# A change to a kernel

A Trainium2 kernel in raw Bass. Each change is traced through the code before it is run; then its result is given, and at the end why.

## The inputs

From the reference program:

~~~python
D_MODEL = 1024
BATCH = 1
SEQ = 128
DEPTH = 2
DEC_BATCH = 1
DEC_SEQ = 512
PAST_LEN = 128
GRID_W = 64
Q_BLOCK = 128
EPS = 1e-6
ROPE_THETA = 10000.0
H_A = 4
DH_A = 32
H_B = 4
DH_B = 64
WIN_R = 8
WIN_C = 16
H_C = 4
Q_LORA = 256
KV_LORA = 128
NOPE_C = 32
ROPE_C = 32
DV_C = 64
CONV_CH = 256
CONV_K = 31
N_BRANCH = 4
N_GROUPS = 4
EXPERTS_PER_GROUP = 4
N_EXPERTS = 16
TOP_K = 2
D_EXPERT = 256
A_QK = H_A * 2 * DH_A
A_V = H_A * 2 * DH_A
B_W = H_B * DH_B
IN_SIZES = (A_QK, A_QK, A_V, B_W, B_W, B_W, Q_LORA, KV_LORA, ROPE_C, 2 * CONV_CH)
IN_COLS = 2 * A_QK + A_V + 3 * B_W + Q_LORA + KV_LORA + ROPE_C + 2 * CONV_CH
kernel_name = 'hybrid_diffusion_prefix_step'
~~~

The reference program's inputs, by name, type and shape:

~~~text
x_prompt: float32 [1, 128, 1024]
x_sample: float32 [1, 512, 1024]
cache_a_k: float32 [1, 2, 128, 4, 64]
cache_a_v: float32 [1, 2, 128, 4, 64]
cache_b_k: float32 [1, 2, 128, 4, 64]
cache_b_v: float32 [1, 2, 128, 4, 64]
cache_c_kv: float32 [1, 2, 128, 128]
cache_c_krope: float32 [1, 2, 128, 32]
c: float32 [1, 1024]
c_ctx: float32 [1024]
norm1_g: float32 [2, 1024]
norm2_g: float32 [2, 1024]
w_ada: float32 [2, 1024, 6144]
b_ada: float32 [2, 6144]
w_in: float32 [2, 1024, 2464]
a_lambda: float32 [2, 4, 32]
a_subln_g: float32 [2, 64]
a_wo: float32 [2, 256, 1024]
b_rpb: float32 [2, 4, 15, 31]
b_wo: float32 [2, 256, 1024]
c_q_norm_g: float32 [2, 256]
c_kv_norm_g: float32 [2, 128]
c_wuq: float32 [2, 256, 256]
c_wukv: float32 [2, 128, 384]
c_wo: float32 [2, 256, 1024]
d_conv_w: float32 [2, 31, 256]
d_conv_b: float32 [2, 256]
d_ln_g: float32 [2, 256]
d_ln_b: float32 [2, 256]
d_wo: float32 [2, 256, 1024]
w_gate: float32 [2, 1024, 4096]
b_gate: float32 [2, 4096]
w_out: float32 [2, 1024, 1024]
moe_w_group: float32 [2, 1024, 4]
moe_b_group: float32 [2, 4]
moe_w_expert: float32 [2, 1024, 16]
moe_b_expert: float32 [2, 16]
moe_w1: float32 [2, 16, 1024, 512]
moe_w2: float32 [2, 16, 256, 1024]
final_norm_g: float32 [1024]
~~~

## The kernel

This version passes the check below. Parts that the changes do not touch are left out, as marked.

~~~python
import math
from contextlib import ExitStack
import concourse.bass as bass
import numpy as np
from concourse import mybir
F32 = mybir.dt.float32
F16 = mybir.dt.float16
BF16 = mybir.dt.bfloat16
I32 = mybir.dt.int32
ALU = mybir.AluOpType
ACT = mybir.ActivationFunctionType
AX_X = mybir.AxisListType.X
ds = bass.ds
P = 128
# ... lines 15 to 17 left out
CTX, LAT = 128, 512
TOK = CTX + LAT
TILES = TOK // P
EPS = 1e-6
GRID_W = 64
# ... lines 23 to 25 left out
HEADS = 4
# ... lines 27 to 45 left out
MAPS = 16
HDS = 12
class Signal:
    def __init__(self, sem, per_layer, before=0):
        self.sem, self.per_layer, self.before = sem, per_layer, before
    def __call__(self, layer, n):
        return self.sem, layer * self.per_layer + (self.before + n)
def build(nc, t):
    ctx = ExitStack()
    with ctx:
        def sb(name, shape, dt=F32):
            return ctx.enter_context(nc.sbuf_tensor(name, shape, dt))
        def sig(name, per_layer=0, before=0):
            return Signal(ctx.enter_context(nc.semaphore(name)), per_layer, before)
        xT = sb("xT", [P, KC, TOK])
        hpart = sb("hpart", [P, KC * TOK])
        hhi = hpart[:, 0:KC * TOK // 2].bitcast(F16).rearrange("p (k n) -> p k n", k=KC)
        hlo = hpart[:, KC * TOK // 2:KC * TOK].bitcast(F16).rearrange("p (k n) -> p k n", k=KC)
# ... lines 64 to 66 left out
        arena = sb("arena", [P, 23072])
        scratch = sb("scratch", [P, 4100])
        bias = sb("bias", [P, HEADS, 14, GRID_W])
        rsb = sb("rsb", [P, TOK])
        zhi = rsb[:, :].bitcast(F16).rearrange("p (c n) -> p c n", c=2)
        zlo = sb("zlo", [P, 2, TOK], F16)
        ident = sb("ident", [P, P])
# ... lines 74 to 81 left out
        rowg = sb("rowg", [P, 64 + 256 + 128])
# ... lines 83 to 92 left out
        stat = sb("stat", [P, 3, MAPS])
        cfa = sb("cfa", [P, 2, 4])
        cstat = sb("cstat", [P, 3, 10])
        ostat = sb("ostat", [P, 3, 4])
# ... lines 97 to 107 left out
        PS = ctx.enter_context(nc.psum_tensor("PS", [P, 4, 1024], F32))
        proj = arena[:, 0:TILES * TOKCOLS].rearrange("p (t n) -> p t n", t=TILES)
        AR = TILES * TOKCOLS * 2
        ab = arena[:, :].bitcast(F16)
        kThi = ab[:, AR:AR + 4608].rearrange("p (c k) -> p c k", c=6)
        kTlo = ab[:, AR + 4608:AR + 9216].rearrange("p (c k) -> p c k", c=6)
        vhi = ab[:, AR + 9216:AR + 13824].rearrange("p (c k) -> p c k", c=6)
        vlo = ab[:, AR + 13824:AR + 18432].rearrange("p (c k) -> p c k", c=6)
        qThi = ab[:, AR + 18432:AR + 22272].rearrange("p (c k) -> p c k", c=6)
        qTlo = ab[:, AR + 22272:AR + 26112].rearrange("p (c k) -> p c k", c=6)
        oThi = ab[:, 0:3840].rearrange("p (c k) -> p c k", c=6)
# ... lines 119 to 125 stand in the diff
        mlo = ab[:, AR + 21504:AR + 26624].rearrange("p (c k) -> p c k", c=KC)
        mwf = [wf[0][:, :], wf[1][:, :]] + [arena[:, 2048 * n:2048 * (n + 1)] for n in range(4)]
        mpt = [arena[:, 8192 + 1024 * n:8192 + 1024 * (n + 1)].bitcast(F16) for n in range(8)]
        mwhi = [whi[0][:, :], whi[1][:, :]] + mpt[0:4]
        mwlo = [wlo[0][:, :], wlo[1][:, :]] + mpt[4:8]
        htok = arena[:, 16384:16384 + TILES * D].rearrange("p (t n) -> p t n", t=TILES)
# ... lines 132 to 137 left out
        xtok = arena[:, 0:TILES * D].rearrange("p (t n) -> p t n", t=TILES)
        ytok = arena[:, 0:TILES * D].rearrange("p (t n) -> p t n", t=TILES)
# ... lines 140 to 156 left out
        ex = scratch[:, 0:2560].rearrange("p (s n) -> p s n", s=4)
        wmix = scratch[:, 2560:3840].rearrange("p (s n) -> p s n", s=2)
        osq = scratch[:, 3840:4096]
# ... lines 160 to 188 left out
        iota, before = rk[:, 0:P], rk[:, P:2 * P]
# ... lines 190 to 199 left out
        def pr(pair):
            return PS[:, pair, 384:1024]
        SEG = [(0, CTX), (CTX, TOK)]
        def bank(n, w=512):
            return PS[:, n // 2, 512 * (n % 2):512 * (n % 2) + w]
# ... lines 205 to 274 left out
        own_out = sig("own_out", 6 * 16)
        s_done = sig("s_done", TILES * MAPS)
        mx_ready = sig("mx_ready", TILES * MAPS)
        ex_ready = sig("ex_ready", TILES * MAPS)
        mix_ready = sig("mix_ready", TILES * 4)
        pt_done = sig("pt_done", TILES * HDS)
        pt_hi = sig("pt_hi", TILES * HDS)
        pt_ready = sig("pt_ready", TILES * HDS, 1)
        pv_done = sig("pv_done", TILES * HDS)
        rec_ready = sig("rec_ready", TILES * HDS)
        o_ready = sig("o_ready", TILES * HDS)
        ovar_ready = sig("ovar_ready", TILES)
        ostd_ready = sig("ostd_ready", TILES)
        on_ready = sig("on_ready", TILES)
        ot_done = sig("ot_done", TILES)
        ot_hi = sig("ot_hi", TILES)
        ot_ready = sig("ot_ready", TILES, 1)
# ... lines 292 to 333 left out
        def passes(pe, out, st_hi, st_lo, mv_hi, mv_lo, first, last):
            for n, (st, mv) in enumerate(((st_hi, mv_hi), (st_hi, mv_lo), (st_lo, mv_hi))):
                ins = pe.matmul(out, st, mv, start=first and n == 0, stop=last and n == 2)
            return ins
        def passes640(pe, pair, st_hi, st_lo, mv_hi, mv_lo, first, last):
            for n, (st, mv) in enumerate(((st_hi, mv_hi), (st_hi, mv_lo), (st_lo, mv_hi))):
                for a, b in SEG:
                    ins = pe.matmul(pr(pair)[:, a:b], st, mv[:, a:b], start=first and n == 0, stop=last and n == 2)
            return ins
        def loops(eng):
# ... lines 344 to 349 stand in the diff
        def _(sp):
            for dst, src in ((ident, t["k_ident"]),
                             (bandf, t["k_band"]), (crow[0:KC, :], t["c_ctx"].rearrange("(k p) -> k p", p=P)),
                             (crow[KC:2 * KC, :], t["c"].rearrange("b (k p) -> (b k) p", p=P)),
                             (crow[2 * KC:3 * KC, :], t["final_norm_g"].rearrange("(k p) -> k p", p=P)),
# ... lines 355 to 357 left out
            with sp.Fori(0, LAYERS) as l:
# ... lines 359 to 363 left out
                small = [
# ... lines 365 to 373 left out
                    (rowg[:, 0:64], t["a_subln_g"][ds(l, 1), :].partition_broadcast(P)),
                    (rowg[:, 64:320], t["c_q_norm_g"][ds(l, 1), :].partition_broadcast(P)),
                    (rowg[:, 320:448], t["c_kv_norm_g"][ds(l, 1), :].partition_broadcast(P)),
# ... lines 377 to 409 left out
                for c, (name, w) in enumerate((("cache_a_k", 256), ("cache_b_k", 256), ("cache_a_v", 256),
# ... lines 411 to 416 left out
                for name, a, n in (("new_a_k", 256, 256), ("new_a_v", C_AV, 256), ("new_b_k", 1024, 256),
# ... lines 418 to 420 left out
                    sp.dma_start(dst, proj[:, 0, a:a + n]).then_inc(own_out.sem, 16)
                sp.dma_start(t["new_c_kv"][:, ds(l, 1)].rearrange("b o s d -> (b o s) d"), proj[:, 0, C_CKV:C_CKR]
                             ).then_inc(own_out.sem, 16)
# ... lines 424 to 469 left out
            sp.wait_ge(*own_out(LAYERS - 1, 6 * 16))
# ... lines 471 to 476 left out
        def _(pe):
# ... lines 478 to 485 left out
            pe.transpose(PS[:, 1, 0:3 * KC], crow[:, :], ident[0:3 * KC, 0:3 * KC]).then_inc(cond_t.sem, 1)
# ... lines 487 to 494 left out
            with pe.Fori(0, LAYERS) as l:
# ... lines 496 to 501 left out
                pe.transpose(bank(6)[0:31, 168:228], rprow[:, :], ident[0:60, 0:60]).then_inc(par_t.sem, 1)
# ... lines 503 to 549 left out
                for (a, b), z0 in zip(SEG, (0, CTX + PAD)):
                    for c in range(2):
                        ins = pe.matmul(pr(0)[:, a:b], ones[:, :], zacc[:, c, z0:z0 + b - a], start=c == 0, stop=c == 1)
                ins.then_inc(mu_done.sem, 1)
                for c in range(2):
                    pe.wait_ge(*zsq_ready(l, c + 1))
                    for a, b in SEG:
                        ins = pe.matmul(pr(1)[:, a:b], ones[:, :], zsg[:, c, a:b], start=c == 0, stop=c == 1)
# ... lines 558 to 561 left out
                for n in range(TILES + 1):
# ... lines 563 to 568 left out
                    for c in range(4):
                        ins = pe.transpose(bank(4 + 2 * (n % 2))[:, c * P:(c + 1) * P], src[:, c * P:(c + 1) * P], ident[:, :])
                    ins.then_inc(ab_t.sem, 1)
                    if own:
                        if n >= 2:
                            pe.wait_ge(*ab_ready(l, 2 * n - 2))
                        for c in range(4):
                            ins = pe.transpose(bank(5 + 2 * (n % 2))[:, c * P:(c + 1) * P],
                                               proj[:, n, C_BQ + c * P:C_BQ + (c + 1) * P], ident[:, :])
# ... lines 578 to 581 left out
                    for c in range(0 if own else 2, 3):
                        src = cn[:, c * P:(c + 1) * P] if own else cache[:, 1024:1152]
                        ins = pe.transpose(bank(0)[:, c * P:(c + 1) * P], src, ident[:, :])
# ... lines 585 to 597 left out
                    for c in range(0 if own else 2, 4):
                        ins = pe.transpose(bank(3)[:, c * P:(c + 1) * P], qkc[:, c * P:(c + 1) * P], ident[:, :])
# ... lines 600 to 603 left out
                def score(ti, tile, m):
                    if ti or m >= 2:
                        pe.wait_ge(*ex_ready(l, ti * MAPS + m - 1))
                    if m < 8:
                        lo, n, c = 32 * (m % 4), 32, m // 4
                    else:
                        lo, n, c = 64 * (m % 2), 64, (m - 8) // 2 + 2
                    q = (slice(lo, lo + n), c, slice(tile * P, (tile + 1) * P))
                    for a, b in SEG if tile else SEG[:1]:
# ... lines 613 to 620 stand in the diff
                        src = wmix[:, hd % 2, :]
                    else:
# ... lines 623 to 629 stand in the diff
                    ins.then_inc(pt_done.sem, 1)
                def values(ti, tile, hd):
                    pe.wait_ge(*pt_ready(l, ti * HDS + hd + 1))
                    if ti or hd >= 2:
                        pe.wait_ge(*o_ready(l, ti * HDS + hd - 1))
                    kts = range(TILES) if tile else (5,)
                    for c, kt in enumerate(kts):
                        ins = passes(pe, bank(6 + hd % 2, 64), pthi[:, hd % 2, c * P:(c + 1) * P],
# ... lines 638 to 657 stand in the diff
                    for b in range(4):
                        pe.wait_ge(*w_lo(l, d2 * 4 + (V_GATE + b + 1)))
                        bhi = [oThi[:, 2 * b + k, :] if b < 3 else zhi[:, k, :] for k in range(2)]
                        blo = [oTlo[:, 2 * b + k, :] if b < 3 else zlo[:, k, :] for k in range(2)]
                        for c in range(2):
                            pe.wait_ge(*m_used(l, d2 * 8 + (2 * b + c - 1)))
# ... lines 664 to 686 left out
                for k in range(KC):
                    pe.wait_ge(*hf_ready(l, KC + k + 1))
                    for a, b in SEG:
                        ins = pe.matmul(pr(3)[0:20, a:b], wr[:, k, :], hf[:, k % 2, a:b], start=k == 0, stop=k == KC - 1)
                    if k >= 2:
                        pe.wait_ge(*htk_ready(l, k - 1))
                    for tile in range(TILES):
                        ins = pe.transpose(pr(k % 2)[:, tile * P:(tile + 1) * P], hf[:, k % 2, tile * P:(tile + 1) * P],
                                           ident[:, :])
                    ins.then_inc(hf_used.sem, 1)
                pe.wait_ge(*lg_ready(l, 1))
                for tile in range(TILES):
                    ins = pe.matmul(bank(4)[:, tile * 20:(tile + 1) * 20], lgT[:, tile * P:(tile + 1) * P],
                                    ident[0:20, 0:20], start=True, stop=True)
# ... lines 701 to 713 left out
                def turn_rows(c, j, ci, first=False):
# ... lines 715 to 717 left out
                    for k in range(KC):
                        ins = pe.transpose(PS[:, 0, k * P:(k + 1) * P], xg[j][:, k * P:(k + 1) * P], ident[:, :])
# ... lines 720 to 780 left out
        def _(act):
# ... lines 782 to 789 left out
            act.copy(schi[:, :, :], scf[:, :, :]).then_inc(cond_f.sem, 1)
            act.wait_ge(*x_odd(0, 2))
            def squares(l, n):
# ... lines 793 to 797 left out
                act.activation(rsb[:, :], rsb[:, :], ACT.Sqrt).then_inc(std_ready.sem, 1)
            def modulate(l, n):
                for k in range(KC):
# ... lines 801 to 803 left out
                    for s, (a, b) in enumerate(SEG):
                        ins = act.activation(hf[:, k % 2, a:b], tmp[:, k % 2, a:b], ACT.Identity,
                                             bias=ada[:, 24 * n + k, s:s + 1])
                    ins.then_inc(hf_ready.sem, 1)
            with act.Fori(0, LAYERS) as l:
                def high(v, j, dst=None, n=2048):
                    act.wait_ge(w_in[j].sem, l * (V_ALL // 2 * 16) + (v // 2 + 1) * 16)
                    act.copy(whi[j][:, 0:n] if dst is None else dst, wf[j][:, 0:n]).then_inc(w_hi.sem, 1)
                def high_at(i, v, j, step=2):
                    act.wait_ge(w_in[j].sem, l * (V_ALL // 2 * 16) + i * (8 * step) + (v // 2 + 1) * 16)
                    act.copy(whi[j][:, :], wf[j][:, :]).then_inc(w_hi.sem, 1)
                act.wait_ge(*params_in(l, 21 * 16))
                act.copy(wuhi[:, :], wuf[:, :]).then_inc(wu_hi.sem, 1)
                act.wait_ge(*lam_sum(l, 1))
                act.activation(lamt[:, 66:68], lamt[:, 64:66], ACT.Exp).then_inc(lam_exp.sem, 1)
# ... lines 819 to 829 left out
                for c in range(2):
                    act.wait_ge(*du_done(l, 3 + c))
                    act.activation(zsg[:, c, :], pr(2 + c), ACT.Sigmoid).then_inc(sig_ready.sem, 1)
                high(V_IN + 3, 1)
                for u in range(2, IN_UNITS):
                    n = 256 if u < IN_UNITS - 1 else 160
                    for tile in range(TILES):
                        g = (u - 2) * TILES + tile
                        act.wait_ge(*proj_done(l, g + 1))
                        act.copy(proj[:, tile, 256 * (u - 2):256 * (u - 2) + n], bank(g % 8, n)
# ... lines 840 to 846 left out
                act.activation(rsb[:, :], rsb[:, :], ACT.Sqrt).then_inc(zstd_ready.sem, 1)
                for c in range(2):
                    act.wait_ge(*zn_ready(l, c + 1))
                    act.activation(zs[:, c, :], zc[:, c, :], ACT.Silu, bias=pcol[:, PC_LB + c:PC_LB + c + 1],
# ... lines 851 to 853 left out
                for br, col in enumerate((C_AV, C_BV)):
                    act.copy(vhi[:, 1:5, 256 * br:256 * br + 256], proj[:, 1:5, col:col + 256])
                    act.copy(vhi[:, 5, 256 * br:256 * br + 256], proj[:, 0, col:col + 256])
                act.copy(vhi[:, 0, 0:512], cache[:, 512:1024]).then_inc(v_hi.sem, 1)
                act.wait_ge(*cv_var(l, 1))
                act.activation(cstat[:, 1, :], cstat[:, 0, :], ACT.Sqrt).then_inc(cv_std.sem, 1)
# ... lines 860 to 863 left out
                def turned(n, br, src, ready):
                    tk = slice(n * P, (n + 1) * P)
                    act.mul(qThi[:, 2 * br:2 * br + 2, tk], src[:, 0:256].rearrange("p (c n) -> p c n", c=2), SCALE[br])
                    act.copy(kThi[:, 2 * br:2 * br + 2, cols(n)], src[:, 256:512].rearrange("p (c n) -> p c n", c=2)
                             ).then_inc(ready.sem, 1)
                for n in range(TILES + 1):
# ... lines 870 to 874 left out
                    else:
                        act.wait_ge(*ab_t(l, 11))
                        act.copy(kThi[:, 0:4, cols(n)], bank(6).rearrange("p (c n) -> p c n", c=4)
# ... lines 878 to 882 left out
                    act.copy(cThi[:, lo:384], bank(0)[:, lo:384]).then_inc(cT_hi.sem, 1)
# ... lines 884 to 888 left out
                    if own:
                        act.copy(qkc[:, 0:256], bank(1, 256))
                    krope = proj[:, n, C_CKR:C_CKR + 32] if own else cache[:, 1152:1184]
                    qk = qkc[:, 256:512].rearrange("p (h n) -> p h n", h=4)
                    act.copy(qk[:, :, 0:32], kv[:, :, 0:32])
                    act.copy(qk[:, :, 32:64], krope.rearrange("p (o n) -> p o n", o=1).to_broadcast([P, 4, 32]))
                    act.copy(vhi[:, kt, 512:768].rearrange("p (h n) -> p h n", h=4), kv[:, :, 32:96]
                             ).then_inc(qkc_raw.sem, 1)
                    act.wait_ge(*c_t(l, n + 1))
                    if own:
                        turned(n, 2, bank(3), c_hi)
# ... lines 900 to 943 stand in the diff
                    high(V_GATE + j, j)
                with act.Fori(0, KC // 2) as d2:
                    for b in range(4):
                        for c in range(2):
                            act.wait_ge(*g_done(l, d2 * 8 + (2 * b + c + 1)))
                            act.wait_ge(*m_used(l, d2 * 8 + (2 * b + c - 1)))
                            act.activation(sg[:, c, :], pr(c), ACT.Sigmoid,
                                           bias=pcol[:, ds(d2 * 2 + (PC_BG + 8 * b + c), 1)]).then_inc(g_ready.sem, 1)
                        high_at(d2, V_GATE + 2 + b, b % 2, 4)
                    for c in range(2):
                        act.wait_ge(*m_ready(l, d2 * 2 + (c + 1)))
                        act.copy(mhi[:, ds(d2 * 2 + c, 1), :].rearrange("p o n -> p (o n)"), macc[:, c, :]
# ... lines 956 to 963 left out
                act.activation(ex5[:, :, :], ex5[:, :, :], ACT.Exp).then_inc(rexp_ready.sem, 1)
# ... lines 965 to 967 left out
                def part_high(c, j, ci, q, first=False):
# ... lines 969 to 971 left out
                    act.copy(mwhi[3 * j + q], mwf[3 * j + q]).then_inc(mw_hi.sem, 1)
                def rows_high(c, j, first=False):
# ... lines 974 to 976 left out
                    act.copy(hshi[j], PS[:, 0, :].rearrange("p (k n) -> p k n", k=KC)).then_inc(hs_hi.sem, 1)
# ... lines 978 to 982 left out
                def act_high(c, j, first=False):
# ... lines 984 to 986 left out
                    act.mul(athi[j], bank(4 + j, 256).rearrange("p (c n) -> p c n", c=2), A_SCALE
                            ).then_inc(at_hi.sem, 1)
                def rows_back(c, j, par, row):
# ... lines 990 to 992 left out
                    act.copy(ybuf[j], PS[:, 3, :]).then_inc(my_ready.sem, 1)
# ... lines 994 to 1023 left out
        def _(pool):
            with pool.Fori(0, LAYERS) as l:
                def low(count, j, dst=None, n=2048):
# ... lines 1027 to 1029 left out
                    pool.tensor_tensor(lo, wf[j][:, 0:n], hi, ALU.subtract).then_inc(w_lo.sem, 1)
# ... lines 1031 to 1076 left out
        def _(dve):
# ... lines 1078 to 1101 left out
            dve.tensor_copy(gfin[:, :], PS[:, 1, 2 * KC:3 * KC]).then_inc(cond_ready.sem, 1)
            def root(l, n):
                dve.wait_ge(*sq_used(l, KC * (n + 1)))
                dve.tensor_scalar(rsb[:, :], pr(2), 1.0 / D, EPS, ALU.mult, ALU.add).then_inc(var_ready.sem, 1)
# ... lines 1106 to 1132 left out
            def bc(ap, shape):
                return ap.to_broadcast(shape)
            with dve.Fori(0, LAYERS) as l:
# ... lines 1136 to 1157 left out
                dve.tensor_tensor(wulo[:, :], wuf[:, :], wuhi[:, :], ALU.subtract).then_inc(wu_ready.sem, 1)
# ... lines 1159 to 1162 left out
                nlam = lamt[:, 69:70]
# ... lines 1164 to 1217 left out
                dve.tensor_scalar(rsb[:, :], pr(1), 1.0 / CONV_CH, EPS, ALU.mult, ALU.add).then_inc(zvar_ready.sem, 1)
# ... lines 1219 to 1228 left out
                ins = dve.tensor_tensor(zlo[:, :, :], zs[:, :, :], zhi[:, :, :], ALU.subtract).then_inc(z_split.sem, 1)
# ... lines 1230 to 1252 left out
                def rotate(src, out, tile, heads):
# ... lines 1254 to 1256 left out
                    dve.tensor_tensor(r1, src, bc(c, [P, heads, 32]), ALU.mult)
                    for half in range(2):
                        for a in range(2):
                            o = 16 * a + 8 * half
                            i = 16 * a + 8 * (1 - half)
                            dve.tensor_tensor(r2[:, :, o:o + 8], src[:, :, i:i + 8],
                                              bc(sinb[:, tile - 1:tile, o:o + 8], [P, heads, 8]), ALU.mult)
# ... lines 1264 to 1268 left out
                def turned(n, br, src, ready):
                    tk = slice(n * P, (n + 1) * P)
                    b2 = slice(2 * br, 2 * br + 2)
                    dve.scalar_tensor_tensor(out=qTlo[:, b2, tk], in0=src[:, 0:256].rearrange("p (c n) -> p c n", c=2),
                                             scalar=SCALE[br], in1=qThi[:, b2, tk], op0=ALU.mult, op1=ALU.subtract)
                    dve.tensor_tensor(kTlo[:, b2, cols(n)], src[:, 256:512].rearrange("p (c n) -> p c n", c=2),
                                      kThi[:, b2, cols(n)], ALU.subtract).then_inc(ready.sem, 1)
                for n in range(TILES + 1):
# ... lines 1277 to 1284 left out
                    if own:
                        if n:
                            dve.wait_ge(*cn_t(l, n))
                        for a, b, r, g in ((0, 256, n, 64), (256, 384, 5 + n, 320)):
                            ins = dve.scalar_tensor_tensor(out=cn[:, a:b], in0=proj[:, n, C_CQ + a:C_CQ + b],
                                                           scalar=cstat[:, 2, r:r + 1], in1=rowg[:, g:g + b - a],
                                                           op0=ALU.mult, op1=ALU.mult)
                        if n == 0:
                            dve.drain()
                            ins = dve.scalar_tensor_tensor(out=proj[:, 0, C_CKV:C_CKR], in0=proj[:, 0, C_CKV:C_CKR],
                                                           scalar=cstat[:, 2, 5:6], in1=rowg[:, 320:448],
# ... lines 1296 to 1300 left out
                    else:
                        dve.nop().then_inc(cn_ready.sem, 1)
                        dve.wait_ge(*ab_hi(l, 11))
                        dve.tensor_tensor(kTlo[:, 0:4, cols(n)], bank(6).rearrange("p (c n) -> p c n", c=4),
                                          kThi[:, 0:4, cols(n)], ALU.subtract).then_inc(ab_ready.sem, 1)
                    dve.wait_ge(*cT_hi(l, n + 1))
                    lo = 0 if own else 256
                    dve.tensor_tensor(cTlo[:, lo:384], bank(0)[:, lo:384], cThi[:, lo:384], ALU.subtract
# ... lines 1309 to 1311 left out
                    dve.tensor_tensor(vlo[:, kt, 512:768].rearrange("p (h n) -> p h n", h=4),
                                      bank(2, 384).rearrange("p (h n) -> p h n", h=4)[:, :, 32:96],
                                      vhi[:, kt, 512:768].rearrange("p (h n) -> p h n", h=4), ALU.subtract
# ... lines 1315 to 1319 left out
                    else:
                        dve.nop().then_inc(qkc_ready.sem, 1)
                    dve.wait_ge(*c_hi(l, n + 1))
                    if own:
                        turned(n, 2, bank(3), c_ready)
# ... lines 1325 to 1385 stand in the diff
                            dve.drain()
                            dve.wait_ge(*b_done(l, d2 * 8 + (2 * b + c + 1)))
                            dve.wait_ge(*g_ready(l, d2 * 8 + (2 * b + c + 1)))
                            dst = mt[:, c, :] if b else macc[:, c, :]
                            dve.tensor_tensor(dst, pr(2 + c), sg[:, c, :], ALU.mult).then_inc(m_used.sem, 1)
# ... lines 1391 to 1395 left out
                    for c in range(2):
                        dve.wait_ge(*m_hi(l, d2 * 2 + (c + 1)))
                        dve.tensor_tensor(mlo[:, ds(d2 * 2 + c, 1), :].rearrange("p o n -> p (o n)"), macc[:, c, :],
                                          mhi[:, ds(d2 * 2 + c, 1), :].rearrange("p o n -> p (o n)"), ALU.subtract
                                          ).then_inc(m_split.sem, 1)
                def residual(k, pair, gate, ready):
                    for s, (a, b) in enumerate(SEG):
                        xk = xT[:, ds(k, 1), a:b].rearrange("p o n -> p (o n)")
                        ins = dve.scalar_tensor_tensor(out=xk, in0=pr(pair)[:, a:b],
# ... lines 1405 to 1415 left out
                dve.tensor_scalar(lgT, pr(3)[0:20, :], rbias[:, 0:1], None, ALU.add).then_inc(lg_ready.sem, 1)
# ... lines 1417 to 1419 left out
                def col(n, shape):
                    return bc(rcol[:, n, :].rearrange("p (t o) -> p t o", o=1), shape)
                T4 = [P, TILES, 4]
                def first_max(src, out, n):
                    dve.tensor_reduce(rcol[:, n, :], src, AX_X, ALU.max)
# ... lines 1425 to 1427 left out
                    dve.tensor_tensor(out, out, bc(tie[:, :].rearrange("p (o n) -> p o n", o=1), T4), ALU.mult)
                    dve.drain()
                    dve.tensor_reduce(rcol[:, 7, :], out, AX_X, ALU.max)
# ... lines 1431 to 1436 left out
                dve.tensor_tensor(ex5[:, :, 0:4], lg, col(0, T4), ALU.subtract)
                w16 = rw[:, :, 0:16].rearrange("p t (g e) -> p t g e", g=4)
                for g in range(4):
                    dve.tensor_tensor(rw[:, :, 4 * g:4 * g + 4], route[:, :, 4 + 4 * g:8 + 4 * g],
                                      bc(oh[:, :, g:g + 1], T4), ALU.mult)
                dve.drain()
                dve.tensor_reduce(sel, rw[:, :, 0:16].rearrange("p t (g e) -> p t e g", g=4), AX_X, ALU.add)
# ... lines 1444 to 1448 left out
                dve.tensor_tensor(ex5[:, :, 4], rcol[:, 2, :], rcol[:, 1, :], ALU.subtract).then_inc(rmax_ready.sem, 1)
                dve.wait_ge(*rexp_ready(l, 1))
                dve.tensor_reduce(rcol[:, 3, :], ex5[:, :, 0:4], AX_X, ALU.add)
# ... lines 1452 to 1455 left out
                dve.reciprocal(rcol[:, 3, :], rcol[:, 5, :])
# ... lines 1457 to 1539 left out
                def part_low(c, j, q):
                    dve.wait_ge(mw_hi.sem, b * 6 + (c * 3 + (q + 1)))
                    dve.tensor_tensor(mwlo[3 * j + q], mwf[3 * j + q], mwhi[3 * j + q], ALU.subtract).then_inc(mw_lo.sem, 1)
# ... lines 1543 to 1651 left out
~~~

## The check

Each version is built for the chip and then run in the instruction-level simulator with its race detector on. The run must end, and the outputs must be finite and agree with the reference within bounds. A version can fail by a data race, a semaphore race, a deadlock, NaN or inf, wrong values, a read of memory that it has not written, or a refusal by the build. The simulator fills memory that was never written with NaN and refuses most reads of bytes that still belong to an earlier tile.

## Change 1, to the kernel above

~~~diff
--- before.py
+++ after.py
@@ -119,7 +119,7 @@
         oTlo = ab[:, 3840:7680].rearrange("p (c k) -> p c k", c=6)
         pthi = ab[:, 7680:8960].rearrange("p (s k) -> p s k", s=2)
         ptlo = ab[:, 8960:10240].rearrange("p (s k) -> p s k", s=2)
-        otok = arena[:, 5120:5888]
+        otok = arena[:, 5120:6656].rearrange("p (s n) -> p s n", s=2)
         wohi = ab[:, AR:AR + 8192].rearrange("p (b c n) -> p b c n", b=4, c=2)
         wolo = ab[:, AR + 8192:AR + 16384].rearrange("p (b c n) -> p b c n", b=4, c=2)
         mhi = ab[:, AR + 16384:AR + 21504].rearrange("p (c k) -> p c k", c=KC)
@@ -344,6 +344,13 @@
             b, m, before = (eng.value_load(loopi[0:1, n:n + 1], min_val=0, max_val=LAYERS * (PAIRS + 1) if n != 1 else PAIRS)
                             for n in range(3))
             return b, m, before, b + before + 1
+        ORDER = (1, 2, 3, 4, 0)
+        HEADS_ALL = TILES * HDS
+        def head(g):
+            if not 0 <= g < HEADS_ALL:
+                return None
+            ti, hd = divmod(g, HDS)
+            return ti, ORDER[ti], hd, ((2 * hd, 2 * hd + 1) if hd < 4 else (hd + 4,))
         def keytile(tile):
             return tile if tile else 5
         @block.sync
@@ -613,8 +620,6 @@
                         k = (slice(lo, lo + n), c, slice(a, b) if tile else slice(TOK, TOK + P))
                         ins = passes(pe, pr(m % 2)[:, a:b], qThi[q], qTlo[q], kThi[k], kTlo[k], True, True)
                     ins.then_inc(s_done.sem, 1)
-                def maps(hd):
-                    return (2 * hd, 2 * hd + 1) if hd < 4 else (hd + 4,)
                 def turn(ti, tile, hd):
                     if hd < 4:
                         pe.wait_ge(*mix_ready(l, ti * 4 + hd + 1))
@@ -623,7 +628,7 @@
                         pe.wait_ge(*ex_ready(l, ti * MAPS + hd + 5))
                         src = ex[:, hd % 4, :]
                     pe.wait_ge(*pt_ready(l, ti * HDS + hd))
-                    if hd == 0:
+                    if ti and hd == 2:
                         pe.wait_ge(*ot_ready(l, ti))
                     for c in range(TILES if tile else 1):
                         ins = pe.transpose(pr(2)[:, c * P:(c + 1) * P], src[:, c * P:(c + 1) * P], ident[:, :])
@@ -638,20 +643,22 @@
                                      ptlo[:, hd % 2, c * P:(c + 1) * P], vhi[:, kt, hd * 64:(hd + 1) * 64],
                                      vlo[:, kt, hd * 64:(hd + 1) * 64], c == 0, c == len(kts) - 1)
                     ins.then_inc(pv_done.sem, 1)
-                for ti, tile in enumerate((1, 2, 3, 4, 0)):
-                    for step in range(HDS + 2):
-                        if step < HDS:
-                            for m in maps(step):
-                                score(ti, tile, m)
-                        if 1 <= step <= HDS:
-                            turn(ti, tile, step - 1)
-                        if step >= 2:
-                            values(ti, tile, step - 2)
-                    pe.wait_ge(*on_ready(l, ti + 1))
-                    pe.wait_ge(*pt_ready(l, (ti + 1) * HDS))
-                    for c in range(6):
-                        ins = pe.transpose(PS[:, 2, c * P:(c + 1) * P], otok[:, c * P:(c + 1) * P], ident[:, :])
-                    ins.then_inc(ot_done.sem, 1)
+                for g in range(-1, HEADS_ALL + 3):
+                    if head(g - 1):
+                        turn(*head(g - 1)[:3])
+                    if head(g + 1):
+                        for m in head(g + 1)[3]:
+                            score(*head(g + 1)[:2], m)
+                    if head(g - 2):
+                        values(*head(g - 2)[:3])
+                    if head(g - 3) and head(g - 3)[2] == HDS - 1:
+                        ti = head(g - 3)[0]
+                        pe.wait_ge(*o_ready(l, (ti + 1) * HDS))
+                        pe.wait_ge(*on_ready(l, ti + 1))
+                        pe.wait_ge(*pt_ready(l, min(g, HEADS_ALL)))
+                        for c in range(6):
+                            ins = pe.transpose(PS[:, 2, c * P:(c + 1) * P], otok[:, ti % 2, c * P:(c + 1) * P], ident[:, :])
+                        ins.then_inc(ot_done.sem, 1)
                 with pe.Fori(0, KC // 2) as d2:
                     pe.wait_ge(*ot_ready(l, TILES))
                     pe.wait_ge(*z_split(l, 1))
@@ -900,44 +907,47 @@
                     else:
                         act.copy(kThi[:, 4:6, cols(n)], bank(3)[:, 256:512].rearrange("p (c n) -> p c n", c=2)
                                  ).then_inc(c_hi.sem, 1)
-                for ti, tile in enumerate((1, 2, 3, 4, 0)):
-                    nk = TOK if tile else P
-                    for step in range(HDS + 2):
-                        if step < HDS:
-                            for m in ((2 * step, 2 * step + 1) if step < 4 else (step + 4,)):
-                                old = (m - 4) % MAPS
-                                oti = ti - (m < 4)
-                                if oti >= 0:
-                                    if old < 8:
-                                        act.wait_ge(*mix_ready(l, oti * 4 + old // 2 + 1))
-                                    else:
-                                        act.wait_ge(*pt_done(l, oti * HDS + old - 4 + 1))
-                                act.wait_ge(*mx_ready(l, ti * MAPS + m + 1))
-                                act.activation(ex[:, m % 4, 0:nk], pr(m % 2)[:, 0:nk], ACT.Exp,
-                                               bias=stat[:, 0, m:m + 1], accum_out=stat[:, 1, m:m + 1]
-                                               ).then_inc(ex_ready.sem, 1)
-                        if 1 <= step <= HDS:
-                            hd = step - 1
-                            act.wait_ge(*pt_done(l, ti * HDS + hd + 1))
-                            if ti or hd >= 2:
-                                act.wait_ge(*pv_done(l, ti * HDS + hd - 1))
-                            act.copy(pthi[:, hd % 2, 0:nk], pr(2)[:, 0:nk]).then_inc(pt_hi.sem, 1)
-                        if step >= 2:
-                            hd = step - 2
-                            m = 2 * hd if hd < 4 else hd + 4
-                            act.wait_ge(*pv_done(l, ti * HDS + hd + 1))
-                            act.wait_ge(*rec_ready(l, ti * HDS + hd + 1))
-                            if ti and hd == 0:
-                                act.wait_ge(*ot_done(l, ti))
-                            act.mul(otok[:, hd * 64:(hd + 1) * 64], bank(6 + hd % 2, 64), stat[:, 2, m:m + 1]
-                                    ).then_inc(o_ready.sem, 1)
-                    act.wait_ge(*ovar_ready(l, ti + 1))
-                    act.activation(ostat[:, 1, :], ostat[:, 0, :], ACT.Sqrt).then_inc(ostd_ready.sem, 1)
-                    act.wait_ge(*ot_done(l, ti + 1))
-                    if ti == 0:
-                        act.wait_ge(*own_out(l, 6 * 16))
-                    act.copy(oThi[:, :, tile * P:(tile + 1) * P], PS[:, 2, 0:768].rearrange("p (c n) -> p c n", c=6)
-                             ).then_inc(ot_hi.sem, 1)
+                for g in range(0, HEADS_ALL + 3):
+                    if head(g):
+                        ti, tile, hd, ms = head(g)
+                        nk = TOK if tile else P
+                        for m in ms:
+                            old = (m - 4) % MAPS
+                            oti = ti - (m < 4)
+                            if oti >= 0:
+                                if old < 8:
+                                    act.wait_ge(*mix_ready(l, oti * 4 + old // 2 + 1))
+                                else:
+                                    act.wait_ge(*pt_done(l, oti * HDS + old - 4 + 1))
+                            act.wait_ge(*mx_ready(l, ti * MAPS + m + 1))
+                            act.activation(ex[:, m % 4, 0:nk], pr(m % 2)[:, 0:nk], ACT.Exp,
+                                           bias=stat[:, 0, m:m + 1], accum_out=stat[:, 1, m:m + 1]
+                                           ).then_inc(ex_ready.sem, 1)
+                    if head(g - 1):
+                        ti, tile, hd, ms = head(g - 1)
+                        nk = TOK if tile else P
+                        act.wait_ge(*pt_done(l, g))
+                        if g >= 3:
+                            act.wait_ge(*pv_done(l, g - 2))
+                        act.copy(pthi[:, hd % 2, 0:nk], pr(2)[:, 0:nk]).then_inc(pt_hi.sem, 1)
+                    if head(g - 2):
+                        ti, tile, hd, ms = head(g - 2)
+                        act.wait_ge(*pv_done(l, g - 1))
+                        act.wait_ge(*rec_ready(l, g - 1))
+                        if ti >= 2 and hd == 0:
+                            act.wait_ge(*ot_done(l, ti - 1))
+                        act.mul(otok[:, ti % 2, hd * 64:(hd + 1) * 64], bank(6 + hd % 2, 64), stat[:, 2, ms[0]:ms[0] + 1]
+                                ).then_inc(o_ready.sem, 1)
+                    if head(g - 2) and head(g - 2)[2] == 6:
+                        act.wait_ge(*ovar_ready(l, head(g - 2)[0] + 1))
+                        act.activation(ostat[:, 1, :], ostat[:, 0, :], ACT.Sqrt).then_inc(ostd_ready.sem, 1)
+                    if head(g - 3) and head(g - 3)[2] == HDS - 1:
+                        ti, tile = head(g - 3)[:2]
+                        act.wait_ge(*ot_done(l, ti + 1))
+                        if ti == 0:
+                            act.wait_ge(*own_out(l, 6 * 16))
+                        act.copy(oThi[:, :, tile * P:(tile + 1) * P], PS[:, 2, 0:768].rearrange("p (c n) -> p c n", c=6)
+                                 ).then_inc(ot_hi.sem, 1)
                 for b in range(WO_UNITS):
                     high(V_WO + b, b % 2, dst=wohi[:, b, :, :].rearrange("p k n -> p (k n)"))
                 for j in range(2):
@@ -1325,61 +1335,70 @@
                     else:
                         dve.tensor_tensor(kTlo[:, 4:6, cols(n)], bank(3)[:, 256:512].rearrange("p (c n) -> p c n", c=2),
                                           kThi[:, 4:6, cols(n)], ALU.subtract).then_inc(c_ready.sem, 1)
-                for ti, tile in enumerate((1, 2, 3, 4, 0)):
-                    nk = TOK if tile else P
-                    for step in range(HDS + 2):
-                        if step < HDS:
-                            for m in ((2 * step, 2 * step + 1) if step < 4 else (step + 4,)):
-                                dve.wait_ge(*s_done(l, ti * MAPS + m + 1))
-                                if 8 <= m < 12 and tile:
-                                    s0 = 6 - 2 * (tile - 1)
-                                    dve.tensor_tensor(pr(m % 2)[:, CTX:TOK], pr(m % 2)[:, CTX:TOK],
-                                                      bias[:, m - 8, s0:s0 + 8, :].rearrange("p r c -> p (r c)"), ALU.add)
-                                    dve.drain()
-                                dve.tensor_reduce(stat[:, 0, m:m + 1], pr(m % 2)[:, 0:nk], AX_X, ALU.max, negate=True
-                                                  ).then_inc(mx_ready.sem, 1)
-                        if 1 <= step <= HDS:
-                            hd = step - 1
-                            dve.wait_ge(*pt_hi(l, ti * HDS + hd + 1))
-                            dve.tensor_tensor(ptlo[:, hd % 2, 0:nk], pr(2)[:, 0:nk], pthi[:, hd % 2, 0:nk], ALU.subtract
-                                              ).then_inc(pt_ready.sem, 1)
-                        if step < HDS:
-                            m = 2 * step if step < 4 else step + 4
-                            nm = 2 if step < 4 else 1
-                            dve.wait_ge(*ex_ready(l, ti * MAPS + m + nm))
-                            dve.reciprocal(stat[:, 2, m:m + nm], stat[:, 1, m:m + nm]).then_inc(rec_ready.sem, 1)
-                            if step < 4:
+                for g in range(-1, HEADS_ALL + 3):
+                    if head(g + 1):
+                        ti, tile, hd, ms = head(g + 1)
+                        nk = TOK if tile else P
+                        for m in ms:
+                            dve.wait_ge(*s_done(l, ti * MAPS + m + 1))
+                            if 8 <= m < 12 and tile:
+                                s0 = 6 - 2 * (tile - 1)
+                                dve.tensor_tensor(pr(m % 2)[:, CTX:TOK], pr(m % 2)[:, CTX:TOK],
+                                                  bias[:, m - 8, s0:s0 + 8, :].rearrange("p r c -> p (r c)"), ALU.add)
                                 dve.drain()
-                                dve.scalar_tensor_tensor(out=cfa[:, 0, step:step + 1], in0=stat[:, 1, m:m + 1],
-                                                         scalar=nlam, in1=stat[:, 2, m + 1:m + 2],
-                                                         op0=ALU.mult, op1=ALU.mult)
-                                dve.drain()
-                                if step >= 2:
-                                    dve.wait_ge(*pt_done(l, ti * HDS + step - 1))
-                                dve.scalar_tensor_tensor(out=wmix[:, step % 2, 0:nk], in0=ex[:, (m + 1) % 4, 0:nk],
-                                                         scalar=cfa[:, 0, step:step + 1], in1=ex[:, m % 4, 0:nk],
-                                                         op0=ALU.mult, op1=ALU.add).then_inc(mix_ready.sem, 1)
-                    dve.wait_ge(*o_ready(l, (ti + 1) * HDS))
-                    oa = otok[:, 0:256].rearrange("p (h n) -> p h n", h=4)
-                    dve.tensor_tensor(osq, otok[:, 0:256], otok[:, 0:256], ALU.mult)
-                    dve.drain()
-                    dve.tensor_reduce(ostat[:, 2, :], osq.rearrange("p (h n) -> p h n", h=4), AX_X, ALU.add)
-                    dve.drain()
-                    dve.tensor_scalar(ostat[:, 0, :], ostat[:, 2, :], 1.0 / 64, EPS, ALU.mult, ALU.add
-                                      ).then_inc(ovar_ready.sem, 1)
-                    dve.wait_ge(*ostd_ready(l, ti + 1))
-                    dve.reciprocal(ostat[:, 2, :], ostat[:, 1, :])
-                    dve.drain()
-                    dve.tensor_tensor(oa, oa, bc(ostat[:, 2, :].rearrange("p (h o) -> p h o", o=1), [P, 4, 64]), ALU.mult)
-                    dve.drain()
-                    dve.tensor_tensor(oa, oa, bc(rowg[:, 0:64].rearrange("p (o n) -> p o n", o=1), [P, 4, 64]), ALU.mult
-                                      ).then_inc(on_ready.sem, 1)
-                    dve.wait_ge(*ot_hi(l, ti + 1))
-                    if ti == 0:
-                        dve.wait_ge(*own_out(l, 6 * 16))
-                    dve.tensor_tensor(oTlo[:, :, tile * P:(tile + 1) * P],
-                                      PS[:, 2, 0:768].rearrange("p (c n) -> p c n", c=6),
-                                      oThi[:, :, tile * P:(tile + 1) * P], ALU.subtract).then_inc(ot_ready.sem, 1)
+                            dve.tensor_reduce(stat[:, 0, m:m + 1], pr(m % 2)[:, 0:nk], AX_X, ALU.max, negate=True
+                                              ).then_inc(mx_ready.sem, 1)
+                    if head(g - 1):
+                        ti, tile, hd, ms = head(g - 1)
+                        nk = TOK if tile else P
+                        dve.wait_ge(*pt_hi(l, g))
+                        dve.tensor_tensor(ptlo[:, hd % 2, 0:nk], pr(2)[:, 0:nk], pthi[:, hd % 2, 0:nk], ALU.subtract
+                                          ).then_inc(pt_ready.sem, 1)
+                    if head(g):
+                        ti, tile, hd, ms = head(g)
+                        nk = TOK if tile else P
+                        m, nm = ms[0], len(ms)
+                        dve.wait_ge(*ex_ready(l, ti * MAPS + m + nm))
+                        dve.reciprocal(stat[:, 2, m:m + nm], stat[:, 1, m:m + nm]).then_inc(rec_ready.sem, 1)
+                        if hd < 4:
+                            dve.drain()
+                            dve.scalar_tensor_tensor(out=cfa[:, 0, hd:hd + 1], in0=stat[:, 1, m:m + 1],
+                                                     scalar=nlam, in1=stat[:, 2, m + 1:m + 2],
+                                                     op0=ALU.mult, op1=ALU.mult)
+                            dve.drain()
+                            if hd >= 2:
+                                dve.wait_ge(*pt_done(l, ti * HDS + hd - 1))
+                            dve.scalar_tensor_tensor(out=wmix[:, hd % 2, 0:nk], in0=ex[:, (m + 1) % 4, 0:nk],
+                                                     scalar=cfa[:, 0, hd:hd + 1], in1=ex[:, m % 4, 0:nk],
+                                                     op0=ALU.mult, op1=ALU.add).then_inc(mix_ready.sem, 1)
+                    if head(g - 2) and head(g - 2)[2] in (5, 7):
+                        ti, _, hd, _ = head(g - 2)
+                        oa = otok[:, ti % 2, 0:256].rearrange("p (h n) -> p h n", h=4)
+                        if hd == 5:
+                            dve.wait_ge(*o_ready(l, ti * HDS + 4))
+                            dve.tensor_tensor(osq, otok[:, ti % 2, 0:256], otok[:, ti % 2, 0:256], ALU.mult)
+                            dve.drain()
+                            dve.tensor_reduce(ostat[:, 2, :], osq.rearrange("p (h n) -> p h n", h=4), AX_X, ALU.add)
+                            dve.drain()
+                            dve.tensor_scalar(ostat[:, 0, :], ostat[:, 2, :], 1.0 / 64, EPS, ALU.mult, ALU.add
+                                              ).then_inc(ovar_ready.sem, 1)
+                        else:
+                            dve.wait_ge(*ostd_ready(l, ti + 1))
+                            dve.reciprocal(ostat[:, 2, :], ostat[:, 1, :])
+                            dve.drain()
+                            dve.tensor_tensor(oa, oa, bc(ostat[:, 2, :].rearrange("p (h o) -> p h o", o=1), [P, 4, 64]),
+                                              ALU.mult)
+                            dve.drain()
+                            dve.tensor_tensor(oa, oa, bc(rowg[:, 0:64].rearrange("p (o n) -> p o n", o=1), [P, 4, 64]),
+                                              ALU.mult).then_inc(on_ready.sem, 1)
+                    if head(g - 3) and head(g - 3)[2] == HDS - 1:
+                        ti, tile = head(g - 3)[:2]
+                        dve.wait_ge(*ot_hi(l, ti + 1))
+                        if ti == 0:
+                            dve.wait_ge(*own_out(l, 6 * 16))
+                        dve.tensor_tensor(oTlo[:, :, tile * P:(tile + 1) * P],
+                                          PS[:, 2, 0:768].rearrange("p (c n) -> p c n", c=6),
+                                          oThi[:, :, tile * P:(tile + 1) * P], ALU.subtract).then_inc(ot_ready.sem, 1)
                 with dve.Fori(0, KC // 2) as d2:
                     for b in range(4):
                         for c in range(2):
~~~

### Trace

1. Hunks in order.
 - `otok` grows from arena 5120:5888 to 5120:6656, in two slots of 768.
 - `ORDER`, `HEADS_ALL` = 60 and `head(g)` are added; `maps` goes.
 - `turn` waits on `ot_ready` at `ti and hd == 2`, no longer at `hd == 0`.
 - The PE loop becomes one pipeline over g = -1..62: turn(g-1), score(g+1), values(g-2), and the otok transposes (into PS[:, 2, 0:768]) when head g-3 has hd 11.
 - ACT: exp(g), pthi(g-1), otok(g-2), Sqrt at hd 6 of g-2, oThi at g-3.
 - DVE: max(g+1), ptlo(g-1), reciprocal and mix(g), norm at hd 5 and 7 of g-2, oTlo at g-3.

2. Arena bytes. Token columns are IN_COLS - 512 = 2464 - 512 = 1952, so proj is 5*1952 = 9760 words and AR = 19520 halves. pthi and ptlo end at half 10240, word 5120, where otok starts. Slot 1 is 5888:6656, inside proj tile 3 (5856:7808). kThi starts at word 9760, so it is untouched. The own_out DMAs shown in full read proj tile 0, words 0:1952, clear of slot 1.

3. Can anything still read proj tile 3 when slot 1 is first written? That write is ACT's mul for g=12 (ti=1), issued at g=14 after `pv_done(l, 13)`. ACT and DVE did their cn, qkc and transpose work before the attention loop, and the score products need it. vlo of branches 0 and 1 is made in omitted lines; PE multiplies by vlo in every head, including the first twelve, before pv_done reaches 13. Slot 0 already touched tiles 2 and 3 at ti=0, tile 2 after only the first pv_done. The omitted DMA lines for `mwf` (words 6144:8192 for n=3) cannot be checked; nothing printed places them before the gate phase.

4. Slot reuse. ti=2 writes slot 0, last used by ti=0: `if ti >= 2 and hd == 0: act.wait_ge(*ot_done(l, ti - 1))` gives ot_done 1, the transposes of ti=0. ti=3 waits for 2, ti=4 for 3. Those transposes also follow on_ready, so DVE's in-place writes of `oa` are covered. Closed.

5. Score and exp. At PE g=-1 head 0 gives maps 0 and 1, with no wait. DVE g=-1 takes their maxima, ACT g=0 the exps. PE g=0 scores maps 2 and 3, waiting for ex_ready 1 and 2: met by ACT g=0. At the tile seam, PE g=11 scores head 12 (ti=1, m=0,1): ex_ready 15 and 16, maps 14 and 15 of heads 10 and 11, which ACT does at g=10 and 11. DVE g=11 then finds s_done. No cycle.

6. Does exp wait for something later in its own chain? Head 13 has m=2,3: old 14,15, oti=0, pt_done 11 and 12. The latter is turn(11), PE g=12, before PE g=13. Head 16 (m=8): old 4, mix of hd 2, head 14, DVE g=14. Both lie earlier than ACT's exp at that g. Closed.

7. Transposes into pr(2). turn(g-1) waits for mix_ready from DVE g-1, or ex_ready from ACT g-1, and for pt_ready count g-1, so ptlo of head g-2 is out; ptlo itself waits for pt_hi. ACT's pthi at g waits for pt_done g and, from g=3, pv_done g-2: slot (g-1)%2 last held head g-3. Twelve heads per tile is even, so hd%2 keeps alternating across the seam.

8. PS[:, 2] is shared by pr(2) (384:1024) and the otok transposes (0:768). Can they collide? At PE g=14: turn(13) (hd 1 of ti=1), score(15), values(12), then `pe.wait_ge(*pt_ready(l, min(g, HEADS_ALL)))`, count 14, so ptlo(13) has finished and its pthi before it. Transposes follow. turn(14) at g=15 has hd 2 and ti=1 and waits for ot_ready(l, 1), DVE's oTlo. So neither reader is overtaken, and banks 4 and 5 stay one engine at a time: ACT's copy follows ot_done, DVE's subtraction follows ot_hi, ACT's next pr(2) copy needs turn(14). For ti=4, g=62 gives min = 60, the full count.

9. Is the removed `ot_ready(l, 0)` wait needed? For ti=0 it meant l*5+1. In layer 1 that is layer 0's last oTlo, which PE already waited for through `pe.wait_ge(*ot_ready(l, TILES))`. In layer 0 it is one early increment, in omitted lines; turn(0) still waits for mix_ready, from a DVE instruction after all of DVE's bank 4 to 7 reads, which themselves follow ACT's hi copies. That orders pr(2) too.

10. Does the drain at the seam hang? PE g=14 needs o_ready 12 (ACT mul(11), g=13) and on_ready 1 (DVE at hd 7 of g-2, g=9). ACT g=14 needs exp(14), pt_done 14, pv_done 13 (PE g=14, before the transposes), then ot_done 1 and own_out. DVE g=14 does max(15), ptlo(13) and mix(14), then waits for ot_hi 1. PE g=15 waits for DVE's last. Every edge points earlier in g or earlier within g=14; the own_out DMAs read data ready before the loop.

11. Split norm. DVE g=7 (hd 5) waits for o_ready 4: heads 0..3 fill otok 0:256 of the slot. ACT's Sqrt is at g=8 with ovar_ready 1; DVE g=9 waits for ostd_ready 1. Meanwhile ACT writes columns 256 and up (hd 4+), disjoint from `oa`. Drains sit between osq, the reduce, the tensor_scalar, the reciprocal and the two products; the Trainium skill warns that a same-engine read after write is unsafe without something between. ostat[0] is rewritten only after ostd_ready, ostat[1] only after the next ovar_ready.

12. stat, cfa and wmix. `stat[:, 2, m]` of head 12 is written at DVE g=12; head 0's value was read by ACT at g=2, before the exp of head 12 that DVE waits for. stat[:, 0] and stat[:, 1] have the same distance of twelve heads. wmix slot 0 at g=12 was last read by turn(2); DVE has waited for pt_hi 12 by then. For hd 2, pt_done(ti*12+1) covers hd 0. cfa has its drain on both sides.

13. Values. values(g-2) waits for pt_ready g-1 (DVE g-1) and o_ready g-3 (head g-4, ACT g-2): bank 6+hd%2 is free. ACT's mul waits for pv_done g-1 and rec_ready g-1, head g-2. Banks 6 and 7 alternate, so PE and ACT are apart.

14. End of loop. values(59) falls at g=61, the transposes at g=62, and ACT's oThi copy waits for ot_done 5 before `high(V_WO + b, ...)` overwrites kThi and vhi. Totals per layer remain 80 s_done, 60 pt_ready, 5 ot_ready, matching the Signal strides. Operand shapes and engines are as before; no GpSimd access to PSUM is added.

15. Weighing. No printed line leaves a fault. The riskiest access is the otok transposes written into PS[:, 2] between turn(13) and turn(14), closed by `pt_ready(l, min(g, HEADS_ALL))` before and `if ti and hd == 2` after. The remaining doubt is in omitted users of arena 5888:6656. The forecast is a pass.

Verdict before the run: it passes the check (chance of passing: 89 in 100).

### Result

The version passed the check.

## Why change 1 passed

A near version failed with a data race:

~~~text
PsumBankConflict: PSUM bank conflict (core 0): Activation READ(PS) and the earlier PE WRITE(PS) both use PSUM bank 4, partitions 0-31, and nothing orders them: the earlier instruction is PE instruction #3111 and engine Activation is only synchronized with PE instructions through #3110.
Prior Instruction I-3235 :  PE Matmult wait:S[pt_ready]>=R[PE_tmp_3222] out=[dt.float32@PS_set+2432:[[4096, 128], [1, 128]]] in=[dt.float32@ident_set:[[128, 128], [1, 128]], dt.float32@scratch_set+2560:[[4100, 128], [1, 128]]] start_tensor_calc=True stop_tensor_calc=True is_transpose=True tile_size=(128, 128) tile_position=(0, 0) 
[cut]
~~~

From that version to this one:

~~~diff
--- before.py
+++ after.py
@@ -629,5 +629,5 @@
                         src = ex[:, hd % 4, :]
                     pe.wait_ge(*pt_ready(l, ti * HDS + hd))
-                    if ti and hd == 3:
+                    if ti and hd == 2:
                         pe.wait_ge(*ot_ready(l, ti))
                     for c in range(TILES if tile else 1):
~~~

The easiest place to break is pair 2 of PSUM, shared by `pr(2)` and the `otok` transposes. At PE g=14 the order is turn(13), score(15), values(12), then the transposes into `PS[:, 2, 0:768]`, banks 4 and 5. ACT's `oThi` copy and DVE's `oTlo` subtraction read them. The next writer there is turn(14), ti=1, hd 2. Its `mix_ready` and `pt_ready` waits are met by DVE instructions issued before DVE's wait on `ot_hi`, so neither proves that either reader has finished. Only `if ti and hd == 2:` with `ot_ready(l, ti)` does: that increment comes from the subtraction, which follows `ot_hi`.

The near version tested `hd == 3`. Its message fits: the PE transpose writes PS offset 2432 = 2*1024 + 384, the start of `pr(2)` in bank 4, and reads scratch offset 2560, `wmix` slot 0, so an even head; hd 2 is likely. The ACT read is cut off; it is likely the `oThi` copy, whose `ot_done` increment precedes turn(14) on PE.

The deciding rule, given by the message and by the Trainium skill's PSUM page, is that two engines must not be unordered on one bank and quadrant. On the other side, `pt_ready(l, min(g, HEADS_ALL))` makes the transposes wait for the readers of turn(13).

On a chip. No chip run of this version is shown, and a pass in the simulator leaves that open.

The trace in hindsight. The forecast was right. Step 8 decided it: it runs PE g=14 and g=15 and names both waits around the `otok` transposes. Step 14 is false where it says that `high(V_WO + b, ...)` "overwrites kThi and vhi": `wohi` covers halves AR to AR+8192, which is `kThi` and part of `kTlo`, while `vhi` starts at AR+9216. The ordering it argues is unaffected. Step 11 is false where it puts a drain between the `tensor_scalar` and the reciprocal: none is printed there, and what orders them is the round trip through ACT, `ovar_ready` and then DVE's wait on `ostd_ready`. Step 3 rests on omitted lines for `vlo` of branches 0 and 1 and for the `mwf` DMAs; step 9 on an unprinted early increment; step 10 on unprinted ordering of the `own_out` DMAs. The pass settles the doubt about other users of arena 5888:6656 for the simulator.

To carry over. When a loop is pipelined across a tile seam and a PSUM pair serves two purposes, find the first write to it after the shared use, and check that the wait on the last reader sits before exactly that write, not one head later.
